# A change to a kernel

A Trainium2 kernel in raw Bass. Each change is traced through the code before it is run; then its result is given, and at the end why.

## The inputs

From the reference program:

~~~python
D_MODEL = 1024
BATCH = 1
SEQ = 2048
DEPTH = 1
D_MIX = D_MODEL
A_HEADS = 4
A_HEAD_DIM = 128
A_WIDTH = A_HEADS * A_HEAD_DIM
CONV_K = 4
CHUNK = 64
B_Q_HEADS = 8
B_KV_HEADS = 2
B_HEAD_DIM = 64
B_GROUP = B_Q_HEADS // B_KV_HEADS
B_WIDTH = B_Q_HEADS * B_HEAD_DIM
B_KV_WIDTH = B_KV_HEADS * B_HEAD_DIM
WINDOW = 128
BLOCK = 128
IN_SIZES = (A_WIDTH, A_WIDTH, A_WIDTH, A_WIDTH, A_HEADS, A_HEADS,
            B_WIDTH, B_KV_WIDTH, B_KV_WIDTH, B_WIDTH)
IN_COLS = sum(IN_SIZES)
DEEPNORM_ALPHA = (2 * DEPTH) ** 0.25
DEEPNORM_BETA = (8 * DEPTH) ** -0.25
LN_EPS = 1e-5
RMS_EPS = 1e-6
L2_EPS = 1e-6
kernel_name = "hybrid_deltanet_swa_sink_alibi_deepnorm"
_drawn_inputs = setup_inputs
def setup_inputs(seed: int = 0) -> dict:
    key = jax.random.key(seed)
    ks = jax.random.split(key, 10)
    x = jax.random.normal(ks[0], (BATCH, SEQ, D_MODEL), jnp.float32)
    col_scale = np.concatenate([
        np.ones(2 * A_WIDTH), np.full(A_WIDTH, DEEPNORM_BETA), np.ones(A_WIDTH + 2 * A_HEADS),
        np.ones(B_WIDTH + B_KV_WIDTH), np.full(B_KV_WIDTH, DEEPNORM_BETA), np.ones(B_WIDTH)]).astype(np.float32)
    w_in = jax.random.normal(ks[1], (DEPTH, D_MODEL, IN_COLS), jnp.float32) * (D_MODEL ** -0.5) * jnp.asarray(col_scale)
    conv_w = jax.random.normal(ks[2], (DEPTH, CONV_K, 3 * A_WIDTH), jnp.float32) * (CONV_K ** -0.5)
    a_log = jnp.log(jax.random.uniform(ks[3], (DEPTH, A_HEADS), jnp.float32, 1.0, 16.0))
    dt = jnp.exp(jax.random.uniform(ks[4], (DEPTH, A_HEADS), jnp.float32, math.log(1e-3), math.log(1e-1)))
    dt_bias = dt + jnp.log(-jnp.expm1(-dt))
    norm_w = 1.0 + 0.02 * jax.random.normal(ks[5], (DEPTH, A_HEAD_DIM), jnp.float32)
    sinks = 0.5 * jax.random.normal(ks[6], (DEPTH, B_Q_HEADS), jnp.float32)
    w_out = jax.random.normal(ks[7], (DEPTH, D_MIX, D_MODEL), jnp.float32) * (D_MIX ** -0.5) * DEEPNORM_BETA
    ln_g = 1.0 + 0.02 * jax.random.normal(ks[8], (DEPTH, D_MODEL), jnp.float32)
    ln_b = 0.02 * jax.random.normal(ks[9], (DEPTH, D_MODEL), jnp.float32)
    return {"x": x, "w_in": w_in, "conv_w": conv_w, "a_log": a_log, "dt_bias": dt_bias,
            "norm_w": norm_w, "sinks": sinks, "w_out": w_out, "ln_g": ln_g, "ln_b": ln_b}
def setup_inputs(seed=0):
    import zlib
    import numpy as np
    out = dict(_drawn_inputs(seed))
    spreads = {}
    factors = {'norm_w': 23.83, 'sinks': 36.698, 'ln_g': 8.98, 'ln_b': 8.558}
    for name, (base, spread) in spreads.items():
        noise = np.random.default_rng([zlib.crc32(name.encode()), seed]).standard_normal(out[name].shape)
        drawn = base * np.exp(spread * noise) if base else spread * noise
        out[name] = __import__('jax').numpy.asarray(drawn.astype(out[name].dtype))
    for name, factor in factors.items():
        out[name] = (out[name] * factor).astype(out[name].dtype)
    return out
~~~

## The kernel

This version passes the check below. Parts that the changes do not touch are left out, as marked.

~~~python
import math
from contextlib import ExitStack
import numpy as np
import concourse.bass as bass
from concourse import mybir
F32 = mybir.dt.float32
F32R = mybir.dt.float32r
U8 = mybir.dt.uint8
ALU = mybir.AluOpType
ACT = mybir.ActivationFunctionType
P = 128
T = 2048
D = 1024
KT = D // P
AH = 4
CONV = 4
UNIT = 512
SBS = T // UNIT
CH = UNIT // P
NT = T // P
LEVELS = 6
PAIRS = 4
BD = 64
ALPHA = 2.0 ** 0.25
LN_EPS, RMS_EPS, L2_EPS = 1e-5, 1e-6, 1e-6
MASKED = -(2.0 ** 100)
# ... lines 27 to 33 stand in the diff
RAW_COPY_AT = (0, 2, 5)
CONV_AT = [[], [(0, 0), (0, 1)], [(0, 2), (0, 3)], [(1, 0), (1, 1)], [(1, 2)], [(1, 3)]]
class Counter:
    def __init__(self, sem, per, start=0):
        self.sem, self.per, self.start = sem, per, start
    def at(self, slot, k):
        h, sb = slot
        return h * (SBS * self.per) + (self.start + sb * self.per + k)
def n_keys(j, s, i):
    return P if s == 0 and i == 0 else 2 * P
def next_slot(slot):
# ... lines 45 to 51 stand in the diff
            return ctx.enter_context(nc.sbuf_tensor(name, shape, dt))
        def sem(name):
            return ctx.enter_context(nc.semaphore(name))
        def counter(name, per):
            return Counter(sem(name), per)
# ... lines 57 to 62 left out
        bank = [ctx.enter_context(nc.psum_tensor(f"bank{i}", [P, 512], F32)) for i in range(8)]
# ... lines 64 to 67 left out
        w = sb("w", [P, 4, 2, KT, P], F32R)
        w_raw = sb("w_raw", [P, 2, KT * P])
# ... lines 70 to 78 stand in the diff
        convw_all = sb("convw_all", [P, AH + 1, 3, CONV])
        convw = sb("convw", [P, 3, CONV])
        normw = sb("normw", [P, 1])
        dtb = sb("dtb", [P, AH])
        alog = sb("alog", [P, AH])
        ba_raw = sb("ba_raw", [P, KT, 2 * AH])
        ba_w = sb("ba_w", [P, 2, KT, 2 * AH], F32R)
# ... lines 86 to 93 stand in the diff
        z_raw = sb("z_raw", [P, UNIT])
# ... lines 95 to 101 stand in the diff
        state = sb("state", [P, P])
        resid = sb("resid", [P, P])
        v_new = sb("v_new", [P, P])
        q_state = sb("q_state", [P, P])
        y_out = sb("y_out", [P, 2, UNIT])
# ... lines 107 to 112 stand in the diff
        rq2 = sb("rq2", [P, CH])
        col_s = sb("col_s", [P, CH])
# ... lines 115 to 128 left out
        bias = z_raw[:].rearrange("p (h n) -> p h n", h=2)
# ... lines 130 to 153 left out
        const_ready = sem("const_ready")
# ... lines 155 to 162 left out
        pre_dve = sem("pre_dve")
# ... lines 164 to 169 left out
        dense_done = counter("dense_done", 4)
        raw_copied = counter("raw_copied", 4)
# ... lines 172 to 182 stand in the diff
        y1_done = counter("y1_done", 2)
        p_done = counter("p_done", 2 * LEVELS)
# ... lines 185 to 191 left out
        ot_done = counter("ot_done", 1)
        ln_ready = counter("ln_ready", 1)
# ... lines 194 to 196 left out
        p_copied = counter("p_copied", 2 * LEVELS)
        t_copied = counter_from_one("t_copied", 2 * (LEVELS - 1))
# ... lines 199 to 206 stand in the diff
        zp_ready = counter("zp_ready", 4)
# ... lines 208 to 210 left out
        t_cleared = counter("t_cleared", 1)
        state_zeroed = sem("state_zeroed")
        state_ready = counter_from_one("state_ready", CH)
        resid_ready = counter("resid_ready", CH)
        q_state_ready = counter("q_state_ready", CH)
# ... lines 216 to 221 stand in the diff
        moved = sem("moved")
# ... lines 223 to 259 left out
        def tiles(b, n=CH):
            return b[:, 0:n * P].rearrange("p (t n) -> p t n", n=P)
        def per_tile(col, n=CH):
            return col.unsqueeze(2).to_broadcast([P, n, P])
        def settle(engine):
            engine.sem_inc(passed[engine], 1)
        def dense(c, sbn, steps, place=None):
            place = c if place is None else place
            for s in steps:
                k, part = divmod(s, 3)
# ... lines 270 to 279 left out
        def next_tiles(j, s):
            nxt = next_slot((j, s))
# ... lines 282 to 296 left out
        def _(sp):
            for one in from_one:
                sp.sem_inc(one, 1)
            def load_x(n):
                sbn, k2 = divmod(n, 4)
                if n >= 4:
                    sp.wait_ge(x_split, n - 3)
# ... lines 304 to 306 left out
            def load_w(c, tile):
                sp.dma_start(w_raw[:, c % 2], tile).then_inc(w_landed[c % 2], 16)
# ... lines 309 to 314 left out
            for n in range(2, 4):
                sp.wait_ge(w_ready, n - 1)
# ... lines 317 to 322 stand in the diff
                    settle(sp)
                    load_w(c, w_in[bass.ds(h * 4 + (4 + c), 1)].rearrange("a p n -> (a p) n"))
                def store_y(s):
                    sp.wait_ge(y_out_ready.sem, y_out_ready.at((h, s), 1))
                    settle(sp)
                    sp.dma_start(y_spill[bass.ds(h, 1), :, s * UNIT:(s + 1) * UNIT].rearrange("a p n -> (a p) n"),
                                 y_out[:, s % 2]).then_inc(y_spilled[s % 2], 16)
# ... lines 330 to 337 left out
            sp.wait_ge(y_out_ready.sem, y_out_ready.at((AH, 0), 0))
            sp.dma_start(dist, c_dist).then_inc(dist_in, 16)
            def attention_unit(j, s):
                if s == 0 and not (type(j) is int and j == PAIRS - 1):
                    for c in range(2):
                        sp.wait_ge(w_ready, j * 2 + (19 + c))
                        settle(sp)
                        load_w(c, w_in[bass.ds(j * 2 + (20 + c), 1)].rearrange("a p n -> (a p) n"))
                if type(j) is int and j == PAIRS - 1:
                    for k in ((0, 1), (2, 3, 4, 5), (6, 7), ())[s]:
                        load_wo(k)
                    if s == SBS - 1:
                        sp.wait_ge(y_spilled[0], 16 * 15 + 1)
# ... lines 351 to 396 left out
        def _(pool):
# ... lines 398 to 426 left out
            for c in range(2):
                pool.wait_ge(dense_done.sem, count_b((0, SBS - 1), c))
                split(c, 16 * 11, 21 + c)
            with pool.Fori(1, PAIRS - 1) as j:
                for c in range(2):
                    pool.wait_ge(dense_done.sem, count_b((j, SBS - 1), c))
                    split(c, j * 16 + 16 * 11, j * 2 + (21 + c))
            for k in range(KT):
# ... lines 435 to 437 left out
                nc.gpsimd.tensor_scalar(wo_rows[k][:, 0], raw, 1.0, None, ALU.mult).then_inc(wo_high, 1)
                pool.wait_ge(wo_high, k + 1)
                nc.gpsimd.tensor_tensor(wo_rows[k][:, 1], raw, wo_rows[k][:, 0], ALU.subtract).then_inc(wo_split, 1)
            pool.wait_ge(gb_in, 32)
            with pool.Fori(0, NT // 2) as t2:
                for i in range(2):
                    pool.wait_ge(normed, t2 * 2 + (i + 1))
                    nc.gpsimd.tensor_tensor(res[i], res[i], gain, ALU.mult).then_inc(scaled, 1)
                    pool.wait_ge(scaled, t2 * 2 + (i + 1))
                    nc.gpsimd.tensor_tensor(res[i], res[i], shift, ALU.add).then_inc(shifted, 1)
        @block.tensor
        def _(pe):
            for c in range(4):
                pe.wait_ge(w_ready, c + 1)
                if c >= 2:
# ... lines 453 to 459 stand in the diff
                    k, part = divmod(n, 3)
                    wp, xp = SPLIT_PARTS[part]
                    last = nc.tensor.matmul(bank[2 + sbn][0:2 * AH], ba_w[:, wp, k, :],
                                            xr[:, xp, k, sbn * UNIT:(sbn + 1) * UNIT], start=(n == 0), stop=(n == 23))
                last.then_inc(ba_projected, 1)
            for i in range(NT):
                pe.wait_ge(ba_copied, i // CH + 1)
                last = nc.tensor.transpose(bank[6][:, i * 8:(i + 1) * 8], ba_ch[:, i * P:(i + 1) * P],
                                           ident[0:2 * AH, 0:2 * AH])
            last.then_inc(ba_done, 1)
            pe.wait_ge(g_ready, 1)
# ... lines 471 to 476 stand in the diff
                sbn = (s + 1) % SBS
                par = s % 2
                done = [0, 0, 0, 0]
                def fill(c, n):
                    a = done[c]
                    if a == 0:
                        if sbn == 0:
                            pe.wait_ge(w_ready, h * 4 + (4 + c + 1))
                        if c >= 2:
                            pe.wait_ge(raw_copied.sem, raw_copied.at(nxt, c - 1))
                        else:
                            pe.wait_ge(raw_copied.sem, raw_copied.at(me, c + 3))
                    ins = dense(c, sbn, range(a, a + n))
# ... lines 490 to 511 stand in the diff
                        ins = nc.tensor.matmul(half_bank[hf][:, i * 256:(i + 1) * 256],
# ... lines 513 to 522 stand in the diff
                ins.then_inc(vtok_done.sem, 1)
                fill(0, 6)
                for hf in range(2):
                    pe.wait_ge(zp_ready.sem, zp_ready.at(me, 2 * hf + 2))
                    for i in range(2):
                        ins = nc.tensor.transpose(half_bank[hf][:, i * P:(i + 1) * P], p_buf[:, 2 * hf + i], ident[:])
                    ins.then_inc(zt_done.sem, 1)
                fill(0, 6)
# ... lines 531 to 536 left out
                for l in range(LEVELS):
                    for hf in range(2):
# ... lines 539 to 542 left out
                        for i in range(2):
                            t = 2 * hf + i
                            ins = nc.tensor.matmul(half_bank[hf][:, i * P:(i + 1) * P], n_buf[:, t], y_inv[:, t],
                                                   start=True, stop=True)
# ... lines 547 to 553 stand in the diff
                                                          y_inv[:, 2 * hf + i], ident[:])
                            ins.then_inc(turn_done.sem, 1)
                    for c, n in LEVEL_FILL[2 * l]:
                        fill(c, n)
                    for hf in range(2):
                        pe.wait_ge(p_copied.sem, p_copied.at(me, 2 * l + hf + 1))
                        if l > 0:
                            pe.wait_ge(t_copied.sem, t_copied.at(me, 2 * (l - 1) + hf + 1))
# ... lines 562 to 568 left out
                for i in range(CH):
# ... lines 570 to 573 left out
                    pe.wait_ge(state_ready.sem, state_ready.at(me, i))
# ... lines 575 to 584 left out
                    fill(3, 2)
# ... lines 586 to 588 left out
                    nc.tensor.matmul(bank[7][:, 0:P], pt[:, i], v_new[:], start=True, stop=True)\
                        .then_inc(o_done.sem, 1)
# ... lines 591 to 600 stand in the diff
            def attention_unit(j, s):
                me = (j, s)
                nxt, kinds = next_tiles(j, s)
                todo = 24 * len(kinds)
                sbn = (s + 1) % SBS
                done = [0]
                def fill(n):
                    for _ in range(min(n, todo - done[0])):
                        c, step = divmod(done[0], 24)
                        if step == 0:
                            if sbn == 0:
                                pe.wait_ge(w_ready, j * 2 + (21 + c))
                            pe.wait_ge(raw_copied.sem, count_b(nxt, c) - 2)
                        ins = dense(c, sbn, [step], place=kinds[c][0])
                        done[0] += 1
                        if step == 23:
                            ins.then_inc(dense_done.sem, 1)
                first = type(j) is int and j == 0 and s == 0
                def scores(i):
# ... lines 620 to 622 left out
                    for hd in range(2):
                        rows = slice(hd * BD, (hd + 1) * BD)
                        if i >= 2:
                            pe.wait_ge(max_ready.sem, max_ready.at(me, 2 * (i - 2) + hd + 1))
                        nc.tensor.matmul(bank[2 + 2 * (i % 2) + hd][:, 0:n], q_in[s % 2][rows, i * P:(i + 1) * P],
                                         k_ch[rows, k0:k0 + n], start=True, stop=True).then_inc(score_done.sem, 1)
# ... lines 629 to 685 left out
            def project_tiles(t2, first):
                for i in range(2):
                    pe.wait_ge(y_low, t2 * 2 + (i + 1))
                    for half in range(2):
                        if not first:
                            pe.wait_ge(res_ready, t2 * 4 + (2 * i + half - 3))
                        for n in range(3 * KT):
                            k, part = divmod(n, 3)
# ... lines 694 to 702 left out
        def _(act):
# ... lines 704 to 714 left out
            def copy_raw(unit, c):
                act.wait_ge(dense_done.sem, dense_done.at(unit, c + 1))
                dst = conv_in[:, c, CONV - 1:] if c < 3 else z_raw[:]
                nc.scalar.activation(dst, dense_bank[c % 2][:], ACT.Copy).then_inc(raw_copied.sem, 1)
# ... lines 719 to 726 left out
            act.wait_ge(pre_dve, 4)
            nc.scalar.activation(pre[:, 2], pre[:, 1], ACT.Exp, scale=-1.0).then_inc(pre_act, 1)
            nc.scalar.activation(pre[:, 3], pre[:, 6], ACT.Exp, scale=-1.0).then_inc(pre_act, 1)
            act.wait_ge(pre_act, 2)
            nc.scalar.activation(pre[:, 4], pre[:, 2], ACT.Ln, bias=1.0).then_inc(pre_act, 1)
            act.wait_ge(g_diff, 2)
            nc.scalar.activation(cols_all[:, :, EG], cols_all[:, :, G_], ACT.Exp).then_inc(pre_act, 1)
            nc.scalar.activation(cols_all[:, :, EKD], pre[:, 4], ACT.Exp).then_inc(pre_act, 1)
            nc.scalar.activation(cols_all[:, :, EGT], bank[4][:, 0:AH * NT].rearrange("p (h t) -> p h t", h=AH),
                                 ACT.Exp).then_inc(pre_act, 1)
            def prepare(unit, s):
# ... lines 738 to 765 stand in the diff
                        nc.scalar.activation(halves(p_buf)[hf], tiles(half_bank[hf], 2), ACT.Copy)\
                            .then_inc(p_copied.sem, 1)
                        if l > 0:
                            act.wait_ge(turn_done.sem, turn_done.at(me, 2 * (l - 1) + hf + 1))
                            nc.scalar.activation(halves(t_inv)[hf], tiles(turn_bank[hf], 2), ACT.Copy)\
                                .then_inc(t_copied.sem, 1)
                    if l in RAW_COPY_AT:
                        c = RAW_COPY_AT.index(l)
                        act.wait_ge(tail_saved.sem, tail_saved.at(me, c + 1))
                        copy_raw(nxt, c)
                act.wait_ge(y_out_ready.sem, y_out_ready.at(me, 0))
                act.wait_ge(raw_copied.sem, raw_copied.at(me, 4))
# ... lines 778 to 794 stand in the diff
            nc.scalar.activation(q_in[0], conv_in[:, 2, CONV - 1:], ACT.Copy).then_inc(moved, 1)
            nc.scalar.activation(z_in[0], z_raw[:], ACT.Copy).then_inc(moved, 1)
            def attention_unit(j, s):
                me = (j, s)
                nxt, kinds = next_tiles(j, s)
                sn = (s + 1) % SBS
                def copy_next(c):
                    act.wait_ge(dense_done.sem, count_b(nxt, c))
                    kind = kinds[c][1]
# ... lines 804 to 806 left out
                    nc.scalar.activation(dst, dense_bank[c % 2][:], ACT.Copy).then_inc(raw_copied.sem, 1)
                if type(j) is int and j == 0 and s == 0:
                    act.wait_ge(moved, 4)
                else:
                    act.wait_ge(raw_copied.sem, count_b(me, 3 if (type(j) is int and j == 0) else 1))
                if not (type(j) is int and j == 0 and s == 0):
                    act.wait_ge(y_b_ready.sem, y_b_ready.at(me, 0))
                nc.scalar.activation(gate[:], z_in[s % 2], ACT.Silu).then_inc(gate_b_ready.sem, 1)
                act.preload_act_table_set(EXP_LN_SET)
                for i in range(CH):
                    keys = slice(0, n_keys(j, s, i))
                    act.wait_ge(nmax_ready.sem, nmax_ready.at(me, i + 1))
                    for hd in range(2):
                        sc = score[:, i % 2, hd, keys]
                        nc.scalar.activation(sc, sc, ACT.Exp, bias=neg_max[:, i, hd:hd + 1],
                                             accum_out=row_sum[:, i, hd:hd + 1]).then_inc(exp_ready.sem, 1)
# ... lines 823 to 830 left out
            def inverse_deviation(t2, i):
                act.wait_ge(moments_ready, t2 * 2 + (i + 1))
                nc.scalar.activation(ln_var[:], moments[:, 1:2], ACT.Ln, bias=eps[:, 1:2]).then_inc(var_ready, 1)
# ... lines 834 to 846 left out
        def _(dve):
            def x_low_part(n):
# ... lines 849 to 851 left out
                nc.vector.tensor_tensor(xr[:, 1, at[0], at[1]], x_stage[n % 4], xr[:, 0, at[0], at[1]], ALU.subtract)\
                    .then_inc(x_split, 1)
            nc.vector.memset(ones[:], 1.0).then_inc(const_ready, 1)
            nc.vector.memset(eps[:, 0:1], L2_EPS)
            nc.vector.memset(eps[:, 1:2], LN_EPS)
            nc.vector.memset(convw_all[:, AH:AH + 1], 0.0)
            nc.vector.memset(conv_in[:, :, 0:CONV - 1], 0.0).then_inc(pre_dve, 1)
            for n in range(4):
# ... lines 860 to 870 stand in the diff
            nc.vector.tensor_scalar(pair_all[:, :, NSINK], pair_all[:, :, SINK], -1.0, None, ALU.mult)\
                .then_inc(pre_dve, 1)
            for n in range(4, 16):
                x_low_part(n)
            def conv(unit, s, c, step):
                acc = (kq[:, s % 2, 1], kq[:, s % 2, 0], v_ch[:])[c]
                tap = conv_in[:, c, step:step + UNIT]
                if step == 0:
                    dve.wait_ge(raw_copied.sem, raw_copied.at(unit, c + 1))
                    nc.vector.tensor_scalar(acc, tap, convw[:, c, 0:1], None, ALU.mult).then_inc(conv_step.sem, 1)
                    return
                dve.wait_ge(conv_step.sem, conv_step.at(unit, 3 * c + step))
# ... lines 883 to 896 left out
            for i in range(SBS):
                dve.wait_ge(ba_projected, i + 1)
                nc.vector.tensor_copy(ba_ch[:, i * UNIT:(i + 1) * UNIT], bank[2 + i][0:2 * AH]).then_inc(ba_copied, 1)
# ... lines 900 to 902 left out
            nc.vector.tensor_tensor(pre[:, 0], ba[:, 1], dtb[:].unsqueeze(2).to_broadcast(heads), ALU.add)\
                .then_inc(pre_dve, 1)
            nc.vector.tensor_copy(pre[:, 6], ba[:, 0])
            dve.wait_ge(pre_dve, 3)
            nc.vector.scalar_tensor_tensor(pre[:, 1], pre[:, 0], -1.0, pre[:, 0], ALU.mult, ALU.max)\
                .then_inc(pre_dve, 1)
            dve.wait_ge(pre_act, 4)
            nc.vector.tensor_scalar(pre[:, 3], pre[:, 3], 1.0, None, ALU.add).then_inc(pre_dve, 1)
            nc.vector.scalar_tensor_tensor(pre[:, 1], pre[:, 0], 0.0, pre[:, 4], ALU.max, ALU.add)\
                .then_inc(pre_dve, 1)
            dve.wait_ge(pre_dve, 5)
            nc.vector.reciprocal(cols_all[:, :, BETA], pre[:, 3]).then_inc(pre_dve, 1)
            dve.wait_ge(pre_dve, 6)
            nc.vector.scalar_tensor_tensor(pre[:, 5], pre[:, 1], -1.0, ea[:].unsqueeze(2).to_broadcast(heads),
                                           ALU.mult, ALU.mult).then_inc(g_ready, 1)
            dve.wait_ge(pre_dve, 7)
# ... lines 919 to 936 stand in the diff
                of_unit = slice(s * CH, (s + 1) * CH)
# ... lines 938 to 959 stand in the diff
                dve.wait_ge(small.sem, small.at(me, 3))
                nc.vector.tensor_tensor(w_ks[:], nb_rk[:], cols[:, EG, of_unit], ALU.mult).then_inc(small.sem, 1)
                dve.wait_ge(decay_ready.sem, decay_ready.at(me, 1))
                for hf in range(2):
                    both = half_bank[hf][:].rearrange("p (t a n) -> p t a n", t=2, a=2)
                    dve.wait_ge(kk_done.sem, kk_done.at(me, hf + 1))
                    nc.vector.tensor_tensor(halves(p_buf)[hf], both[:, :, 0], halves(decay)[hf], ALU.mult)\
                        .then_inc(zp_ready.sem, 1)
                    nc.vector.tensor_tensor(halves(pt)[hf], both[:, :, 1], halves(decay)[hf], ALU.mult)\
                        .then_inc(zp_ready.sem, 1)
                dve.wait_ge(ktok_done.sem, ktok_done.at(me, 1))
                nc.vector.tensor_tensor(k_dec, tiles(bank[5]), per_tile(kd_s[:]), ALU.mult)\
                    .then_inc(k_dec_ready.sem, 1)
                for hf in range(2):
                    dve.wait_ge(zt_done.sem, zt_done.at(me, hf + 1))
                    nc.vector.tensor_tensor(halves(n_buf)[hf], tiles(half_bank[hf], 2),
                                            per_tile(nb_rk[:, 2 * hf:2 * hf + 2], 2), ALU.mult).then_inc(n_ready.sem, 1)
                dve.wait_ge(t_cleared.sem, t_cleared.at(me, 1))
                for hf in range(2):
                    dve.wait_ge(n_ready.sem, n_ready.at(me, hf + 1))
                    settle(dve)
                    nc.vector.copy_predicated(halves(t_inv)[hf], first.unsqueeze(1).to_broadcast([P, 2, P]),
                                              halves(n_buf)[hf]).then_inc(t1_ready.sem, 1)
# ... lines 983 to 996 left out
                for i in range(CH):
# ... lines 998 to 1002 left out
                    nc.vector.scalar_tensor_tensor(resid[:], bank[5][:, 0:P], w_ks[:, one], beta_v[:, i],
                                                   ALU.mult, ALU.add).then_inc(resid_ready.sem, 1)
                    dve.wait_ge(qs_done.sem, qs_done.at(me, i + 1))
                    nc.vector.tensor_scalar(q_state[:], bank[6][:, 0:P], cols[:, EG, s * CH + i:s * CH + i + 1], None,
                                            ALU.mult).then_inc(q_state_ready.sem, 1)
# ... lines 1008 to 1014 left out
                    nc.vector.scalar_tensor_tensor(state[:], state[:], cols[:, EGT, s * CH + i:s * CH + i + 1],
                                                   bank[5][:, 0:P], ALU.mult, ALU.add).then_inc(state_ready.sem, 1)
                    dve.wait_ge(o_done.sem, o_done.at(me, i + 1))
                    dve.wait_ge(q_state_ready.sem, q_state_ready.at(me, i + 1))
                    nc.vector.tensor_tensor(o_tok[:, i], bank[7][:, 0:P], q_state[:], ALU.add).then_inc(o_ready.sem, 1)
                    dve.wait_ge(o_ready.sem, o_ready.at(me, i + 1))
                    nc.vector.tensor_tensor_reduce(out=o_scaled[:, i], in0=o_tok[:, i], in1=o_tok[:, i], scale=1.0,
                                                   scalar=0.0, op0=ALU.mult, op1=ALU.add, accum_out=ss_o[:, one])\
# ... lines 1023 to 1025 left out
                nc.vector.scalar_tensor_tensor(rms_in[:], ss_o[:], 1.0 / (P * P), rq2[:], ALU.mult, ALU.mult)\
                    .then_inc(small.sem, 1)
                dve.wait_ge(rms_ln_ready.sem, rms_ln_ready.at(me, 1))
# ... lines 1029 to 1039 stand in the diff
            def attention_unit(j, s):
                me = (j, s)
                if s == 0:
                    nc.vector.tensor_copy(pair[:], pair_all[:, bass.ds(j, 1)].rearrange("p a c h -> p (a c) h"))\
                        .then_inc(pair_staged, 1)
                    dve.wait_ge(pair_staged, j + 1)
                    for hd in range(2):
                        nc.vector.tensor_scalar(bias[:, hd], dist, pair[:, SLOPE, hd:hd + 1], None, ALU.mult)\
                            .then_inc(bias_ready, 1)
                    dve.wait_ge(bias_ready, j * 2 + 2)
                if type(j) is int and j == 0:
                    dve.wait_ge(vt_done.sem, s + 1)
                    nc.vector.tensor_copy(v_tok[:, s * CH:(s + 1) * CH], tiles(bank[6])).then_inc(vt_copied.sem, 1)
# ... lines 1053 to 1109 left out
            def normalise(t2, i):
                dve.wait_ge(xt_in[i], t2 * 16 + 16)
                dve.wait_ge(out_sent[i], t2 * 16 + 1)
                for half in range(2):
                    part = slice(half * UNIT, (half + 1) * UNIT)
# ... lines 1115 to 1136 left out
def layout(x, w_in, conv_w, a_log, dt_bias, norm_w, sinks, w_out, ln_g, ln_b):
    aw, bw, kvw = AH * P, 2 * PAIRS * BD, 2 * BD
    at = np.cumsum([0, aw, aw, aw, aw, AH, AH, bw, kvw, kvw, bw])
# ... lines 1140 to 1150 left out
    tiles = np.stack([wi[:, c].reshape(KT, P, P).transpose(1, 0, 2).reshape(P, KT * P) for c in cols])
    w_ba = wi[:, ba:ba + 2 * AH].reshape(KT, P, 2 * AH).transpose(1, 0, 2)
    cw = np.asarray(conv_w)[0].reshape(CONV, 3, AH, P).transpose(3, 2, 1, 0)
    rows = np.concatenate([np.arange(aw)] + [aw + p for p in pair])
# ... lines 1155 to 1176 left out
def kernel(**inputs):
# ... lines 1178 to 1180 left out
    nc = bacc.Bacc("TRN2", target_bir_lowering=False, num_devices=1, dynamic_dma_scratch_size=1024)
    args = [nc.dram_tensor(n, arrays[n].shape, mybir.dt.from_np(arrays[n].dtype), kind="ExternalInput").ap()
# ... lines 1183 to 1188 stand in the diff
~~~

## The check

Each version is built for the chip and then run in the instruction-level simulator with its race detector on. The run must end, and the outputs must be finite and agree with the reference within bounds. A version can fail by a data race, a semaphore race, a deadlock, NaN or inf, wrong values, a read of memory that it has not written, or a refusal by the build. The simulator fills memory that was never written with NaN and refuses most reads of bytes that still belong to an earlier tile. The race detector takes semaphore waits and drains, with what follows from them, as order. Queue order serves between TensorE's matmuls and transposes, except in the row-tile case below; on another engine it does not order a compute instruction's write after an earlier compute instruction's read, whatever the distance. It also counts as data races, when nothing orders them, two engines on one PSUM bank and 32-partition quadrant, reads included; two matmuls from different row tiles of one tiling mode into one bank and quadrant; and two Pool instructions in which different Q7 cores both read or both write the same 16 partitions, the cores being counted from each operand's start partition. A wait on an engine's compute instruction covers its earlier compute instructions. Most reads of SBUF or PSUM bytes last written under another tensor's name are refused, padding included.

## Change 1, to the kernel above

~~~diff
--- before.py
+++ after.py
@@ -27,7 +27,7 @@
 EXP_LN_SET = "natural_log_exp_and_others"
 N_CONST = 10
 LOWEST = -3.0e38
-COPY_AT = {4: [[0], [1], [], [2, 3]], 2: [[], [0], [], [1]], 0: [[]] * 4}
+COPY_AT = {4: [[0], [], [1], [2, 3]], 2: [[], [], [0], [1]], 0: [[]] * 4}
 SPLIT_PARTS = ((0, 0), (0, 1), (1, 0))
 LEVEL_FILL = [[(0, 2), (1, 2)], [(1, 4)], [(1, 4)], [(1, 5)], [(1, 5)], [(1, 4)],
               [(2, 4)], [(2, 5)], [(2, 5)], [(2, 5)], [(2, 5)], []]
@@ -45,7 +45,7 @@
     h, sb = slot
     return (h, sb + 1) if sb < SBS - 1 else (h + 1, 0)
 def build_layer(nc, xT, x, w_in, w_ba, conv_w, a_log, dt_bias, norm_w, sinks, w_out, ln_g, ln_b,
-                c_tri, c_ident, c_masks, c_dist, c_slope, y_spill, out):
+                c_tri, c_ident, c_masks, c_dist, c_slope, y_spill, g_rows, out):
     ctx = ExitStack()
     with ctx:
         def sb(name, shape, dt=F32):
@@ -70,9 +70,7 @@
         ident = sb("ident", [P, P])
         tri = sb("tri", [P, P])
         eps = sb("eps", [P, 2])
-        tri_r = sb("tri_r", [P, P], F32R)
-        ident_r = sb("ident_r", [P, P], F32R)
-        closed_r = sb("closed_r", [P, P], F32R)
+        closed = sb("closed", [P, P])
         masks = sb("masks", [P, 1 + LEVELS, P], U8)
         first, levels = masks[:, 0], masks[:, 1:]
         ones = sb("ones", [P, P])
@@ -86,8 +84,7 @@
         G_, EG, BETA, NBETA, EKD, EGT = range(6)
         cols_all = sb("cols_all", [P, AH, 6, NT])
         cols = sb("cols", [P, 6, NT])
-        g_all = sb("g_all", [P, AH, 2, NT], F32R)
-        g_r = sb("g_r", [P, 2, NT], F32R)
+        sums_sq = sb("sums_sq", [P, 2, CH])
         conv_in = sb("conv_in", [P, 3, CONV - 1 + UNIT])
         kq = sb("kq", [P, 2, 2, UNIT])
         v_ch = sb("v_ch", [P, UNIT])
@@ -95,7 +92,6 @@
         gate = sb("gate", [P, UNIT])
         np_buf = sb("np_buf", [P, 2, CH, P])
         n_buf, p_buf = np_buf[:, 0], np_buf[:, 1]
-        sq = np_buf[:].rearrange("p a t n -> p (a t n)")
         work = sb("work", [P, 8, CH, P])
         decay, pt, y_inv, t_inv, k_dec, beta_v, o_tok, o_scaled = (work[:, i] for i in range(8))
         x_stage = [work[:, 2 * i:2 * i + 2].rearrange("p a t n -> p a (t n)") for i in range(4)]
@@ -107,6 +103,7 @@
         masks_raw = y_out[:].rearrange("p a n -> p (a n)")[:, 0:(1 + LEVELS) * P]
         pre = gate[:, 0:7 * AH * NT].rearrange("p (a h t) -> p a h t", a=7, h=AH)
         ba_ch = work[0:2 * AH, 4:8].rearrange("p a t n -> p (a t n)")
+        g_turned = work[0:AH * NT, 7, 0]
         ea = sb("ea", [P, AH])
         ln_ss = sb("ln_ss", [P, 2, CH])
         r_k = sb("r_k", [P, CH])
@@ -172,11 +169,10 @@
         conv_step = counter("conv_step", 9)
         conv_ready = counter("conv_ready", 3)
         tail_saved = counter("tail_saved", 3)
-        prep_ready = counter("prep_ready", 3)
+        prep_ready = counter("prep_ready", 2)
         gate_ready = counter("gate_ready", 1)
-        gb_done = counter("gb_done", 1)
+        qtok_done = counter("qtok_done", 1)
         kk_done = counter("kk_done", 2)
-        ss_done = counter("ss_done", 1)
         ktok_done = counter("ktok_done", 1)
         vtok_done = counter("vtok_done", 1)
         zt_done = counter("zt_done", 2)
@@ -199,8 +195,13 @@
         rms_ln_ready = counter("rms_ln_ready", 1)
         o_scale_ready = counter("o_scale_ready", 1)
         cols_staged = sem("cols_staged")
+        g_copied = sem("g_copied")
+        g_turn_done = sem("g_turn_done")
+        g_turned_ready = sem("g_turned_ready")
+        g_stored = sem("g_stored")
+        g_row_in = counter("g_row_in", 16)
         convw_staged = sem("convw_staged")
-        gdiff_ready = counter("gdiff_ready", 1)
+        gdiff_ready = counter("gdiff_ready", CH)
         small = counter("small", 6)
         beta_v_ready = counter("beta_v_ready", 1)
         k_dec_ready = counter("k_dec_ready", 1)
@@ -216,6 +217,7 @@
         v_new_ready = counter("v_new_ready", CH)
         o_ready = counter("o_ready", CH)
         ss_ready = counter("ss_ready", CH)
+        kq_ss_ready = counter("kq_ss_ready", 2 * CH)
         o_scaled_ready = counter("o_scaled_ready", 1)
         y_out_ready = counter_from_one("y_out_ready", 1)
         y_spilled = [sem_from_one(f"y_spilled{i}") for i in range(2)]
@@ -317,6 +319,9 @@
                 load_w(n, w_in[n])
             for n in range(4, 16):
                 load_x(n)
+            sp.wait_ge(g_turned_ready, 1)
+            sp.dma_start(g_rows[0:AH * NT], g_turned).then_inc(g_stored, 16)
+            sp.dma_start(g_rows[AH * NT:(AH + 1) * NT], g_turned[0:NT]).then_inc(g_stored, 16)
             with sp.Fori(0, AH) as h:
                 def load_next_w(c):
                     sp.wait_ge(w_ready, h * 4 + (4 + c - 1))
@@ -453,7 +458,7 @@
                     pe.wait_ge(raw_copied.sem, c - 1)
                 pe.wait_ge(x_split, 4)
                 dense(c, 0, range(24)).then_inc(dense_done.sem, 1)
-            pe.wait_ge(const_ready, 6)
+            pe.wait_ge(const_ready, 4)
             for sbn in range(SBS):
                 pe.wait_ge(x_split, 4 * (sbn + 1))
                 for n in range(24):
@@ -471,6 +476,14 @@
             g_cols = pre[:, 5].rearrange("p h t -> p (h t)")
             nc.tensor.matmul(bank[3][:, 0:AH * NT], tri[:], g_cols, start=True, stop=True).then_inc(g_sums, 1)
             nc.tensor.matmul(bank[4][:, 0:AH * NT], ones[:], g_cols, start=True, stop=True).then_inc(g_sums, 1)
+            pe.wait_ge(g_copied, 1)
+            nc.tensor.transpose(bank[5][0:AH * NT, 0:P], pre[:, 2].rearrange("p h t -> p (h t)"), ident[:])\
+                .then_inc(g_turn_done, 1)
+            def turn_o(unit):
+                pe.wait_ge(o_scaled_ready.sem, o_scaled_ready.at(unit, 1))
+                for i in range(CH):
+                    ins = nc.tensor.transpose(bank[6][:, i * P:(i + 1) * P], o_scaled[:, i], ident[:])
+                ins.then_inc(ot_done.sem, 1)
             def slot_program(h, s):
                 me = (h, s)
                 nxt = next_slot(me)
@@ -490,22 +503,16 @@
                     done[c] = a + n
                     if done[c] == 24:
                         ins.then_inc(dense_done.sem, 1)
-                pe.wait_ge(cols_staged, h * 2 + 2)
-                pe.wait_ge(t_copied.sem, t_copied.at(me, 0))
-                nc.tensor.matmul(bank[4][:], ident_r[:], closed_r[:].unsqueeze(1).to_broadcast([P, CH, P]),
-                                 start=True, stop=False, skip_group_check=True)
+                pe.wait_ge(prep_ready.sem, prep_ready.at(me, 1))
+                if s > 0:
+                    pe.wait_ge(o_ready.sem, o_ready.at(me, 0))
+                    pe.wait_ge(state_ready.sem, state_ready.at(me, 0))
                 for i in range(CH):
-                    for part in range(2):
-                        col = g_r[:, part, s * CH + i:s * CH + i + 1].to_broadcast([P, P])
-                        ins = nc.tensor.matmul(bank[4][:, i * P:(i + 1) * P], col, tri_r[:],
-                                               start=False, stop=(part == 1 and i == CH - 1), skip_group_check=True)
-                ins.then_inc(gb_done.sem, 1)
-                fill(0, 4)
-                pe.wait_ge(prep_ready.sem, prep_ready.at(me, 2))
-                for j in range(2 * CH):
-                    ins = nc.tensor.matmul(bank[7][:, j:j + 1], sq[:, j * P:(j + 1) * P], ones[:, 0:1],
-                                           start=True, stop=True)
-                ins.then_inc(ss_done.sem, 1)
+                    ins = nc.tensor.transpose(bank[7][:, i * P:(i + 1) * P], kq[:, par, 1, i * P:(i + 1) * P], ident[:])
+                ins.then_inc(qtok_done.sem, 1)
+                for i in range(CH):
+                    ins = nc.tensor.transpose(bank[5][:, i * P:(i + 1) * P], kq[:, par, 0, i * P:(i + 1) * P], ident[:])
+                ins.then_inc(ktok_done.sem, 1)
                 for hf in range(2):
                     for i in range(2):
                         t = 2 * hf + i
@@ -513,10 +520,10 @@
                                                kq[:, par, 0, t * P:(t + 1) * P], kq[:, par, :, t * P:(t + 1) * P],
                                                start=True, stop=True)
                     ins.then_inc(kk_done.sem, 1)
-                for i in range(CH):
-                    ins = nc.tensor.transpose(bank[5][:, i * P:(i + 1) * P], kq[:, par, 0, i * P:(i + 1) * P], ident[:])
-                ins.then_inc(ktok_done.sem, 1)
-                pe.wait_ge(prep_ready.sem, prep_ready.at(me, 3))
+                    if hf == 0 and s > 0:
+                        turn_o((h, s - 1))
+                fill(0, 4)
+                pe.wait_ge(prep_ready.sem, prep_ready.at(me, 2))
                 pe.wait_ge(y_out_ready.sem, y_out_ready.at(me, 0))
                 for i in range(CH):
                     ins = nc.tensor.transpose(bank[6][:, i * P:(i + 1) * P], v_ch[:, i * P:(i + 1) * P], ident[:])
@@ -547,7 +554,6 @@
                         ins.then_inc(p_done.sem, 1)
                         if l > 0:
                             if l == 1:
-                                pe.wait_ge(gdiff_ready.sem, gdiff_ready.at(me, 1))
                                 pe.wait_ge(k_dec_ready.sem, k_dec_ready.at(me, 1))
                             for i in range(2):
                                 ins = nc.tensor.transpose(turn_bank[hf][:, i * P:(i + 1) * P],
@@ -591,10 +597,8 @@
                     fill(3, 1)
                 fill(3, 4)
                 assert done == [24] * 4, done
-                pe.wait_ge(o_scaled_ready.sem, o_scaled_ready.at(me, 1))
-                for i in range(CH):
-                    ins = nc.tensor.transpose(bank[6][:, i * P:(i + 1) * P], o_scaled[:, i], ident[:])
-                ins.then_inc(ot_done.sem, 1)
+                if s == SBS - 1:
+                    turn_o(me)
             with pe.Fori(0, AH) as h:
                 for s in range(SBS):
                     slot_program(h, s)
@@ -738,28 +742,37 @@
                 kq_s = kq[:, s % 2].rearrange("p a n -> p (a n)")
                 act.wait_ge(conv_ready.sem, conv_ready.at(unit, 2))
                 nc.scalar.activation(kq_s, kq_s, ACT.Silu).then_inc(prep_ready.sem, 1)
-                act.wait_ge(prep_ready.sem, prep_ready.at(unit, 1))
-                nc.scalar.activation(sq, kq_s, ACT.Square).then_inc(prep_ready.sem, 1)
                 act.wait_ge(conv_ready.sem, conv_ready.at(unit, 3))
                 nc.scalar.activation(v_ch[:], v_ch[:], ACT.Silu).then_inc(prep_ready.sem, 1)
+            def load_g_row(unit, row):
+                rows = g_rows[bass.ds(row, CH)].rearrange("t n -> (t n)")
+                act.dma_start(decay.rearrange("p t n -> p (t n)"), rows.partition_broadcast(P)).then_inc(g_row_in.sem, 16)
+            act.wait_ge(g_stored, 32)
+            load_g_row((0, 0), 0)
             prepare((0, 0), 0)
             def slot_program(h, s):
                 me = (h, s)
                 nxt = next_slot(me)
                 if s == 0:
                     act.preload_act_table_set(EXP_LN_SET)
-                act.wait_ge(ss_done.sem, ss_done.at(me, 1))
-                nc.scalar.activation(ln_ss[:], bank[7][:, 0:2 * CH].rearrange("p (a t) -> p a t", a=2), ACT.Ln,
-                                     bias=eps[:, 0:1]).then_inc(ln_ready.sem, 1)
+                for a, sem_in, src, squares in ((1, qtok_done, bank[7], p_buf), (0, ktok_done, bank[5], n_buf)):
+                    act.wait_ge(sem_in.sem, sem_in.at(me, 1))
+                    for i in range(CH):
+                        nc.scalar.activation(squares[:, i], src[:, i * P:(i + 1) * P], ACT.Square,
+                                             accum_out=sums_sq[:, a, i:i + 1]).then_inc(kq_ss_ready.sem, 1)
+                act.wait_ge(kq_ss_ready.sem, kq_ss_ready.at(me, 2 * CH))
+                nc.scalar.activation(ln_ss[:], sums_sq[:], ACT.Ln, bias=eps[:, 0:1]).then_inc(ln_ready.sem, 1)
                 act.wait_ge(ln_ready.sem, ln_ready.at(me, 1))
                 nc.scalar.activation(r_k[:], ln_ss[:, 0], ACT.Exp, scale=-0.5).then_inc(rk_ready.sem, 1)
                 nc.scalar.activation(rq2[:], ln_ss[:, 1], ACT.Exp, scale=-1.0).then_inc(rk_ready.sem, 1)
-                act.wait_ge(gdiff_ready.sem, gdiff_ready.at(me, 1))
+                act.wait_ge(gdiff_ready.sem, gdiff_ready.at(me, CH))
                 nc.scalar.activation(decay, decay, ACT.Exp).then_inc(decay_ready.sem, 1)
                 for hf in range(2):
                     act.wait_ge(y1_done.sem, y1_done.at(me, hf + 1))
                     nc.scalar.activation(halves(y_inv)[hf], tiles(half_bank[hf], 2), ACT.Copy)\
                         .then_inc(y1_copied.sem, 1)
+                act.wait_ge(zp_ready.sem, zp_ready.at(me, 4))
+                load_g_row(nxt, h * NT + (s + 1) * CH)
                 for l in range(LEVELS):
                     for hf in range(2):
                         act.wait_ge(p_done.sem, p_done.at(me, 2 * l + hf + 1))
@@ -778,17 +791,19 @@
                 nc.scalar.activation(gate[:], z_raw[:], ACT.Silu).then_inc(gate_ready.sem, 1)
                 act.wait_ge(y_ready.sem, y_ready.at(me, 2 * LEVELS))
                 prepare(nxt, s + 1)
-                copy_raw(nxt, 3)
                 act.preload_act_table_set(EXP_LN_SET)
                 act.wait_ge(small.sem, small.at(me, 5))
                 nc.scalar.activation(rms_ln[:], rms_in[:], ACT.Ln, bias=eps[:, 0:1]).then_inc(rms_ln_ready.sem, 1)
                 act.wait_ge(small.sem, small.at(me, 6))
                 nc.scalar.activation(o_scale[:], rms_sum[:], ACT.Exp, scale=-0.5).then_inc(o_scale_ready.sem, 1)
+                copy_raw(nxt, 3)
             with act.Fori(0, AH) as h:
                 for s in range(SBS):
                     slot_program(h, s)
             act.wait_ge(y_out_ready.sem, y_out_ready.at((AH, 0), 0))
-            act.wait_ge(prep_ready.sem, 3 * (SBS * AH + 1))
+            act.wait_ge(prep_ready.sem, prep_ready.at((AH, 0), 2))
+            act.wait_ge(raw_copied.sem, raw_copied.at((AH, 0), 4))
+            act.wait_ge(g_row_in.sem, g_row_in.at((AH, 0), 16))
             act.wait_ge(tail_saved.sem, 3 * (SBS * AH + 1))
             nc.scalar.activation(k_ch[:, 0:UNIT], conv_in[:, 0, CONV - 1:], ACT.Copy).then_inc(moved, 1)
             nc.scalar.activation(v_ch[:], conv_in[:, 1, CONV - 1:], ACT.Copy).then_inc(moved, 1)
@@ -860,11 +875,9 @@
                 x_low_part(n)
             dve.wait_ge(const_in, 16 * N_CONST)
             nc.vector.tensor_copy(masks[:].rearrange("p a n -> p (a n)"), masks_raw).then_inc(masks_ready, 1)
-            nc.vector.tensor_copy(tri_r[:], tri[:]).then_inc(const_ready, 1)
-            nc.vector.tensor_copy(ident_r[:], ident[:]).then_inc(const_ready, 1)
-            nc.vector.tensor_scalar(closed_r[:], tri[:], -1.0, -MASKED, ALU.add, ALU.mult).then_inc(const_ready, 1)
+            nc.vector.tensor_scalar(closed[:], tri[:], -1.0, -MASKED, ALU.add, ALU.mult).then_inc(const_ready, 1)
             nc.vector.tensor_copy(ba_w[:, 0], ba_raw[:]).then_inc(const_ready, 1)
-            dve.wait_ge(const_ready, 5)
+            dve.wait_ge(const_ready, 3)
             nc.vector.tensor_tensor(ba_w[:, 1], ba_raw[:], ba_w[:, 0], ALU.subtract).then_inc(const_ready, 1)
             nc.vector.tensor_scalar(normw[:], normw[:], float(P) ** -0.5, None, ALU.mult).then_inc(const_ready, 1)
             nc.vector.tensor_copy(convw[:], convw_all[:, 0]).then_inc(convw_staged, 1)
@@ -919,18 +932,26 @@
             nc.vector.tensor_scalar(cols_all[:, :, NBETA], cols_all[:, :, BETA], -1.0, None, ALU.mult)\
                 .then_inc(pre_dve, 1)
             dve.wait_ge(g_ready, 1)
-            nc.vector.tensor_copy(g_all[:, :, 0], pre[:, 5]).then_inc(pre_dve, 1)
-            dve.wait_ge(pre_dve, 9)
-            nc.vector.tensor_tensor(g_all[:, :, 1], pre[:, 5], g_all[:, :, 0], ALU.subtract).then_inc(pre_dve, 1)
             dve.wait_ge(g_sums, 2)
+            nc.vector.tensor_copy(pre[:, 2], bank[3][:, 0:AH * NT].rearrange("p (h t) -> p h t", h=AH))\
+                .then_inc(g_copied, 1)
             nc.vector.tensor_copy(cols_all[:, :, G_], bank[3][:, 0:AH * NT].rearrange("p (h t) -> p h t", h=AH))\
                 .then_inc(g_diff, 1)
             dve.wait_ge(g_diff, 1)
             nc.vector.tensor_tensor(pre[:, 4], bank[4][:, 0:AH * NT].rearrange("p (h t) -> p h t", h=AH),
                                     cols_all[:, :, G_], ALU.subtract).then_inc(g_diff, 1)
+            dve.wait_ge(g_turn_done, 1)
+            nc.vector.tensor_copy(g_turned, bank[5][0:AH * NT, 0:P]).then_inc(g_turned_ready, 1)
             dve.wait_ge(masks_ready, 1)
             dve.wait_ge(pre_act, 7)
-            dve.wait_ge(pre_dve, 10)
+            dve.wait_ge(pre_dve, 8)
+            def gated(unit, s):
+                h = unit[0]
+                dve.wait_ge(ot_done.sem, ot_done.at(unit, 1))
+                dve.wait_ge(gate_ready.sem, gate_ready.at(unit, 1))
+                dve.wait_ge(y_spilled[s % 2], h * 32 + (16 * (s // 2) + 1))
+                nc.vector.scalar_tensor_tensor(y_out[:, s % 2], bank[6][:], normw[:], gate[:], ALU.mult, ALU.mult)\
+                    .then_inc(y_out_ready.sem, 1)
             def slot_program(h, s):
                 me = (h, s)
                 nxt = next_slot(me)
@@ -938,22 +959,23 @@
                 def next_conv(c, step):
                     conv(nxt, (s + 1) % SBS, c, step)
                 if s == 0:
-                    nc.vector.tensor_copy(g_r[:], g_all[:, bass.ds(h, 1)].rearrange("p a c t -> p (a c) t"))\
-                        .then_inc(cols_staged, 1)
                     nc.vector.tensor_copy(cols[:], cols_all[:, bass.ds(h, 1)].rearrange("p a c t -> p (a c) t"))\
                         .then_inc(cols_staged, 1)
                     nc.vector.memset(state[:], 0.0).then_inc(state_zeroed, 1)
-                    dve.wait_ge(cols_staged, h * 2 + 2)
+                    dve.wait_ge(cols_staged, h + 1)
                 if s == SBS - 1:
                     nc.vector.tensor_copy(convw[:], convw_all[:, bass.ds(h + 1, 1)].rearrange("p a c t -> p (a c) t"))\
                         .then_inc(convw_staged, 1)
+                if s > 0:
+                    gated((h, s - 1), s - 1)
                 dve.wait_ge(ln_ready.sem, ln_ready.at(me, 1))
                 nc.vector.scalar_tensor_tensor(col_s[:], ln_ss[:, 0], 0.5, cols[:, G_, of_unit], ALU.mult, ALU.add)\
                     .then_inc(small.sem, 1)
                 dve.wait_ge(small.sem, small.at(me, 1))
-                dve.wait_ge(gb_done.sem, gb_done.at(me, 1))
-                nc.vector.tensor_tensor(decay, tiles(bank[4]), per_tile(col_s[:]), ALU.subtract)\
-                    .then_inc(gdiff_ready.sem, 1)
+                dve.wait_ge(g_row_in.sem, g_row_in.at(me, 16))
+                for i in range(CH):
+                    nc.vector.scalar_tensor_tensor(decay[:, i], decay[:, i], col_s[:, i:i + 1], closed[:],
+                                                   ALU.subtract, ALU.add).then_inc(gdiff_ready.sem, 1)
                 dve.wait_ge(rk_ready.sem, rk_ready.at(me, 1))
                 nc.vector.tensor_tensor(nb_rk[:], cols[:, NBETA, of_unit], r_k[:], ALU.mult).then_inc(small.sem, 1)
                 nc.vector.tensor_tensor(kd_s[:], cols[:, EKD, of_unit], r_k[:], ALU.mult).then_inc(small.sem, 1)
@@ -1029,11 +1051,8 @@
                 nc.vector.tensor_tensor(rms_sum[:], rms_ln[:], ln_ss[:, 1], ALU.add).then_inc(small.sem, 1)
                 dve.wait_ge(o_scale_ready.sem, o_scale_ready.at(me, 1))
                 nc.vector.tensor_tensor(o_scaled, o_tok, per_tile(o_scale[:]), ALU.mult).then_inc(o_scaled_ready.sem, 1)
-                dve.wait_ge(ot_done.sem, ot_done.at(me, 1))
-                dve.wait_ge(gate_ready.sem, gate_ready.at(me, 1))
-                dve.wait_ge(y_spilled[s % 2], h * 32 + (16 * (s // 2) + 1))
-                nc.vector.scalar_tensor_tensor(y_out[:, s % 2], bank[6][:], normw[:], gate[:], ALU.mult, ALU.mult)\
-                    .then_inc(y_out_ready.sem, 1)
+                if s == SBS - 1:
+                    gated(me, s)
             with dve.Fori(0, AH) as h:
                 for s in range(SBS):
                     slot_program(h, s)
@@ -1183,6 +1202,7 @@
             for n in ORDER]
     y_spill = nc.dram_tensor("y_spill", (KT, P, T), F32, kind="Internal").ap()
     out = nc.dram_tensor("out", (T, D), F32, kind="ExternalOutput").ap()
-    build_layer(nc, *args, y_spill, out)
+    g_rows = nc.dram_tensor("g_rows", ((AH + 1) * NT, P), F32, kind="Internal").ap()
+    build_layer(nc, *args, y_spill, g_rows, out)
     r = run_bass_kernel_spmd(nc, [arrays], core_ids=[0])
     return r.results[0]["out"].reshape(1, T, D)
~~~

### Trace

1. Hunks in order.
 - COPY_AT moves a copy from i=1 to i=2.
 - `closed`, `sums_sq`, `g_turned` (work slice 7) and DRAM `g_rows` replace the F32R tensors and `sq`.
 - `prep_ready` goes from 3 to 2 per slot, `gdiff_ready` from 1 to 4. `qtok_done`, `kq_ss_ready` and `g_row_in` are added.
 - SP stores G rows to DRAM.
 - PE: const count 4, a transpose into bank 5, `turn_o` deferred into the next slot, q/k transposes into banks 7 and 5.
 - ACT: squares with accumulator, row loads into `decay`, `copy_raw(nxt, 3)` moved.
 - DVE: setup counts, `gated` deferred, four `scalar_tensor_tensor` for decay.

2. Setup counts. `const_ready`: ones 1, closed 2, `ba_w[:, 0]` 3, `ba_w[:, 1]` 4; the waits of 3 and 4 match. `pre_dve`: conv memset 1, NSINK 2, `pre[:, 0]` 3, `pre[:, 1]` 4, `pre[:, 3]` 5, `pre[:, 1]` 6, BETA 7, NBETA 8; the final wait of 8 matches. `cols_staged` now rises once per head and is awaited at `h + 1`.

3. Is `pre[:, 2]` free for G? ACT's `Ln` read it before `pre_act` reached 4, which DVE awaited. PE transposes it after `g_copied`: [128, 64] to bank 5 [64, 128]. Bank 5 was last read by the `ba_ch` copy for i=3, covered by `ba_copied` 4. DVE copies it to `g_turned` after `g_turn_done`. Those bytes were `x_stage[3]` and `ba_ch`; the x reads precede `ba_projected`, and the PE reads of `ba_ch` precede `g_turn_done`. Same tensor `work`, so no foreign name.

4. DRAM. SP stores rows 0..63, then rows 64..79 from the first 16, each +16. ACT waits the full 32 before any load. Loads read `g_rows[row:row+4]`, starting at 0, then `h*16 + (s+1)*4`: 4, 8, 12, 16, and last 64..67, inside 80 rows and written. Only one load is in flight: the next is issued after `zp_ready.at(me, 4)`, which follows DVE's wait of `g_row_in.at(me, 16)`. Counts: 16 at the first slot, 272 = 17*16 at the end; `at((AH, 0), 16)` = 256 + 16. The Trainium skill's rule that only the full 16 means landed is kept.

5. `decay` values. Old: closed[p,n] + G[n] − col_s[p]. New: (G[n] − col_s[p]) + closed[p,n], the same formula, with row h*16 + s*4 + i matching `p h t`. `closed` is 0 or −2^100, so Exp gives 0 as before. In slot (0,0) the load overwrites `x_stage[0]`, but g_stored follows all x reads. Later overwrites follow DVE's last decay read, at `zp_ready` 4.

6. PE slot start. The removed `t_copied.at(me, 0)` wait guarded bank 4; the previous slot's levels already awaited every `t_copied`. In slot 0 the ACT and DVE reads of bank 4 precede `prep_ready`: ACT runs `prepare` after them, and after `g_stored`, which follows DVE. Bank 5's DVE copy of G is covered likewise. For s>0, `o_ready.at(me, 0)` and `state_ready.at(me, 0)` cover DVE's reads of banks 7 and 5. For s=0 with h>0, the earlier `turn_o` awaited `o_scaled_ready`, later still on DVE.

7. Bank collisions. ACT squares bank 7 after `qtok_done` and bank 5 after `ktok_done`. DVE reads bank 5 for `k_dec` only after `decay_ready`, later on ACT than the squares. PE's next bank 5 use at l=1 awaits `k_dec_ready`; that printed wait suggests a turn bank there, though the definition is left out. The removed `gdiff_ready` wait protected the old bank 4 read, which is gone. The kk banks were released by `y_ready`, awaited in `prepare` ahead of `prep_ready`.

8. Junk square outputs go to `p_buf` and `n_buf`. Their PE readers of the previous slot precede `qtok_done`. DVE rewrites both after `decay_ready`. `sums_sq` is [k, q] by a=0 and 1; transposed rows are tokens, so the free sum is over channels, the layout `ln_ss` had. Its earlier Ln read was closed by `ln_ready`. ScalarE may read PSUM, and the accumulator is a stated feature of ACTIVATE.

9. Deferred `gated`. In slot 1 DVE waits `ot_done` of slot 0; PE issues `turn_o` after kk hf=0, needing only `prep_ready`, `o_ready`, `state_ready` and `o_scaled_ready`, all from slot 0. No cycle there. Bank 6's vtok write waits `y_out_ready.at(me, 0)`, 2 in slot 1, which is that `gated`. ACT's overwrite of `gate` waits the same value. `gated` uses s−1 for parity and `y_spilled`, so slot 2's store target is guarded. At s=3 both halves run at the end, so a head never straddles the loop edge. PE's `fill` comes after `turn_o`, so even SP weight loads behind a store of slot 2 do not block it.

10. Does `copy_raw(nxt, 3)` overwrite `z_raw` while ACT's own gate Silu reads it? The removed self-wait on `prep_ready` once separated them. Now `small` 6 follows DVE's wait of `rms_ln_ready`, an ACT increment later than the Silu; the copy sits after that wait. PE's dense bank 1 for the next slot waits `raw_copied.at(me, 4)`, produced without needing that fill.

11. After the loop: 17 prepares give 34 = `at((AH, 0), 2)`; raw copies total 68 = `at((AH, 0), 4)`, now awaited before `z_raw` is read. The surplus row load is awaited by ACT before it moves buffers. Could SP's `dist` load land on `decay` while that row load is in flight? SP waits only `y_out_ready`; where `dist` lives is left out, so nothing printed puts it on `decay`.

12. COPY_AT: c=3's fill needs copy 1, now after the exps of i=2. Those need scores(2), which need max_ready of tile 0. A cycle would need the c=3 fill issued ahead of scores(2), after 72 earlier steps; the call sites are left out.

13. Weighing. No printed line leaves an unordered access, a wrong count or an illegal operand. The riskiest new access is ACT's row load into `decay`, closed by `act.wait_ge(zp_ready.sem, zp_ready.at(me, 4))` and the `g_row_in` waits. Residual doubt lies in the unseen alias of `dist` and the attention fill placement. The forecast is a pass.

Verdict before the run: it passes the check (chance of passing: 73 in 100).

### Result

The version passed the check.

## Why change 1 passed

A near version failed with a data race:

~~~text
RaceCondition: Single-core race (core 0)
WRITE(work) without proper synchronization with prior op WRITE(work) which is Pool instruction #14, but this WRITE is only synchronized with Pool instructions through #13.
Prior Instruction I-412 :  PL TensorCopy out=[dt.float32@work_set+1536:[[4096, 128], [1, 512]]] in=[dt.float32@ident_set:[[128, 128], [0, 4], [1, 128]]]  update:S[t_cleared]++1
Current Instruction I-5329 : DVE TensorCopy wait:S[g_turn_done]>=1 out=[dt.float32@work_set+1536:[[4096, 64], [1, 128]]] in=[dt.float32@bank5_set:[[512, 64], [1, 128]]]  update:S[g_turned_ready]++1
~~~

From that version to this one:

~~~diff
--- before.py
+++ after.py
@@ -104,5 +104,5 @@
         pre = gate[:, 0:7 * AH * NT].rearrange("p (a h t) -> p a h t", a=7, h=AH)
         ba_ch = work[0:2 * AH, 4:8].rearrange("p a t n -> p (a t n)")
-        g_turned = work[0:AH * NT, 3, 0]
+        g_turned = work[0:AH * NT, 7, 0]
         ea = sb("ea", [P, AH])
         ln_ss = sb("ln_ss", [P, 2, CH])
@@ -803,4 +803,5 @@
             act.wait_ge(y_out_ready.sem, y_out_ready.at((AH, 0), 0))
             act.wait_ge(prep_ready.sem, prep_ready.at((AH, 0), 2))
+            act.wait_ge(raw_copied.sem, raw_copied.at((AH, 0), 4))
             act.wait_ge(g_row_in.sem, g_row_in.at((AH, 0), 16))
             act.wait_ge(tail_saved.sem, 3 * (SBS * AH + 1))
~~~

The weak spot is the setup scratch `g_turned`, 64 partitions carved out of `work`, whose slices have other users. In the near version it was `work[0:AH * NT, 3, 0]`, slice 3, which is `t_inv`.

The message's offset 1536 is 3 × 512. There Pool instruction #14 writes all 512 columns of 128 partitions from `ident` and raises `t_cleared`. The DVE copy into `g_turned` waits only for `g_turn_done`, and the message says its order reaches Pool only through #13. DVE waits for `t_cleared` later, inside `slot_program`. So two engines wrote the same bytes in no fixed order; the race rule is the check's, and the pair comes from the message.

`g_turned = work[0:AH * NT, 7, 0]` moves the scratch to `o_scaled`. Earlier uses of that slice, `x_stage[3]` and `ba_ch`, are finished by `g_turn_done`. The first printed write to it afterwards is DVE's own `out=o_scaled[:, i]`. It comes after DVE's `g_row_in` wait, and ACT issues that load only after `act.wait_ge(g_stored, 32)`, so both of SP's reads of `g_turned` have ended. Pool's initialisation lines are left out; that they spare slice 7 rests on the pass.

The other added line, `act.wait_ge(raw_copied.sem, raw_copied.at((AH, 0), 4))`, makes ACT's last copy into `z_raw` finish before `z_raw` is read after the loop. It does not touch the reported pair, and no run shown tests it alone.

On a chip. No chip run of this version is shown, and a pass in the simulator leaves that open.

The trace in hindsight. The forecast was right. Step 3 decides it, by clearing slice 7's former users, but it does not mention Pool's write to `t_inv`, slice 3 of the same `work`, nor the later writes to `o_scaled`; step 4 supplies the `g_stored` wait that closes the latter. Step 13 ranks the `decay` load as riskiest, while the near run broke at `g_turned`.

Step 7 is false in "`y_ready`, awaited in `prepare`": that wait stands in ACT's `slot_program`, just before `prepare(nxt, s + 1)`. The order it claims survives.

Step 7's turn bank, step 11's place of `dist` and step 12's call sites rested on left-out lines. The run shows no race or deadlock from them under the check; it does not show where those lines stand.

To carry over. When setup scratch is carved out of a shared work buffer, list every engine that writes that slice, including one that initialises it early for a later loop, and find the wait that orders each against the scratch write and its last read.
